# A change to a kernel

A Trainium2 kernel in raw Bass. Each change is traced through the code before it is run; then its result is given, and at the end why.

## The inputs

From the reference program:

~~~python
D_MODEL = 1024
BATCH = 1
SEQ = 256
DEPTH = 2
HEAD_DIM = 64
MIX_WIDTH = D_MODEL
DIFF_WIDTH = MIX_WIDTH // 2
DIFF_HEADS = DIFF_WIDTH // (2 * HEAD_DIM)
SWA_WIDTH = MIX_WIDTH - DIFF_WIDTH
SWA_Q_HEADS = SWA_WIDTH // HEAD_DIM
SWA_KV_HEADS = 2
SWA_GROUP = SWA_Q_HEADS // SWA_KV_HEADS
WINDOW = 128
BLOCK = 128
D_FF = ((8 * D_MODEL // 3 + 127) // 128) * 128
ROPE_THETA = 10000.0
ALPHA = (2.0 * DEPTH) ** 0.25
BETA = (8.0 * DEPTH) ** -0.25
LN_EPS = 1e-5
RMS_EPS = 1e-5
DQ = DIFF_HEADS * 2 * HEAD_DIM
DK = DIFF_HEADS * 2 * HEAD_DIM
DV = DIFF_HEADS * 2 * HEAD_DIM
SQ = SWA_Q_HEADS * HEAD_DIM
SK = SWA_KV_HEADS * HEAD_DIM
SV = SWA_KV_HEADS * HEAD_DIM
IN_COLS = DQ + DK + DV + SQ + SK + SV
CHUNK = 64
D_A = D_MODEL // 2
S5_H = 16
S5_G = D_A // S5_H
S5_P = 64
DT_MIN = 1e-3
DT_MAX = 1e-1
D_B = D_MODEL - D_A
POOL_WINDOWS = (2, 4, 8, 16)
POOL_GROUPS = len(POOL_WINDOWS)
POOL_C = D_B // POOL_GROUPS
SB_HEADS = 16
SB_HEAD_DIM = D_MODEL // SB_HEADS
TOP_K = 2
def setup_inputs(seed=0):
    out = dict(first_inputs(seed))
    for name, value in second_inputs(seed + 1).items():
        if name != "x":
            out[name + "_2"] = value
    return out
def setup_inputs(seed=0):
    import zlib
    import numpy as np
    out = dict(_drawn_inputs(seed))
    spreads = {}
    factors = {'swa_sink': 8.0,
     's5_lambda_re_2': 8.0,
     's5_b_im_2': 2.894,
     's5_c_re_2': 2.69,
     's5_c_im_2': 3.368,
     'ln_ffn_g_2': 3.963}
    for name, (base, spread) in spreads.items():
        noise = np.random.default_rng([zlib.crc32(name.encode()), seed]).standard_normal(out[name].shape)
        drawn = base * np.exp(spread * noise) if base else spread * noise
        out[name] = jnp.asarray(drawn.astype(out[name].dtype))
    for name, factor in factors.items():
        out[name] = (out[name] * factor).astype(out[name].dtype)
    return out
~~~

## The kernel

This version passes the check below. Parts that the changes do not touch are left out, as marked.

~~~python
import math
from contextlib import ExitStack, contextmanager
import numpy as np
import concourse.bass as bass
from concourse import mybir
ALU = mybir.AluOpType
ACT = mybir.ActivationFunctionType
F32 = mybir.dt.float32
F32R = mybir.dt.float32r
I32 = mybir.dt.int32
AX_X = mybir.AxisListType.X
P = 128
T = 256
TT = T // P
D = 1024
KD = D // P
DEPTH = 2
# ... lines 18 to 25 left out
HD = 64
SCALE = HD ** -0.5
# ... lines 28 to 30 left out
WINDOW = 128
# ... lines 32 to 44 left out
PAIRS = N_EXPERTS // 2
PAIR_ROUNDS = (PAIRS - 4) // 2
BEFORE_MOE = [2 * DEPTH * FF_UNITS + DEPTH * HYBRID_UNITS + S5_UNITS + PLE_UNITS]
BEFORE_MOE.append(BEFORE_MOE[0] + STICK_UNITS + PLE_UNITS)
N_UNITS = BEFORE_MOE[-1]
STREAM_AT = 16512
PLE = 256
G5, P5, H5 = 32, 64, 16
S5_TILES = G5 * P5 // P
CHUNK = 4
N_CHUNKS = T // CHUNK
POOL_COLS = P + 32
POOL_WINDOWS = (2, 4, 8, 16)
SLOTS = 64
ELSEWHERE = 4096.0
TWO_PI = 2.0 * math.pi
PI_IN = 3.1415925
ROUND = 1.5 * 2.0 ** 23
TP_HI = 6.28125
TP_MID = float(np.float32(TWO_PI - TP_HI) * 1.0)
TP_MID = math.floor((TWO_PI - TP_HI) * 2.0 ** 21) / 2.0 ** 21
TP_LO = TWO_PI - TP_HI - TP_MID
# ... lines 67 to 72 stand in the diff
C_FREQ, C_TIME, C_PAR, C_END = 0, 32, 288, 290
class Tally:
    def __init__(self, engine):
        self.engine, self.n, self.term = engine, {}, {}
    def __call__(self, sem, k=1):
        self.n[id(sem)] = self.n.get(id(sem), 0) + k
        return self.n[id(sem)] + self.term.get(id(sem), 0)
    def ahead(self, sem, k):
        return self.n.get(id(sem), 0) + k + self.term.get(id(sem), 0)
    @contextmanager
    def loop(self, rounds, per_round):
        start = {id(s): self.n.get(id(s), 0) for s, _ in per_round}
        before = dict(self.n)
        with self.engine.Fori(0, rounds) as i:
            self.term = {id(s): i * k for s, k in per_round}
            yield i
        for s, k in per_round:
            assert self.n.get(id(s), 0) - start[id(s)] == k, (s, k, self.n.get(id(s), 0) - start[id(s)])
            self.n[id(s)] = start[id(s)] + rounds * k
        for key, n in self.n.items():
            assert key in start or n == before.get(key), "a semaphore waited for, but not named"
        self.term = {}
def program(nc, a, out):
    with ExitStack() as ctx:
        def sb(name, shape, dt=F32):
            return ctx.enter_context(nc.sbuf_tensor(name, shape, dt))
        def bank(name):
            return ctx.enter_context(nc.psum_tensor(name, [P, 512], F32))
        def sem(name):
            return ctx.enter_context(nc.semaphore(name))
        raw = [sb(f"raw{i}", [P, UNIT]) for i in range(RAW)]
        hi = [sb(f"w_hi{i}", [P, UNIT], F32R) for i in range(RAW)]
        x = sb("x_rows", [P, TT, D])
        xt_hi = sb("xt_hi", [P, KD, T], F32R)
        xt_lo = sb("xt_lo", [P, KD, T], F32R)
        gate_h = sb("gate_h", [P, 2, TT, HALF])
        gate_act, h = gate_h[:, 0], gate_h[:, 1]
        ht_hi = sb("ht_hi", [P, 2, T], F32R)
        ht_lo = sb("ht_lo", [P, 2, T], F32R)
        ln_gb = sb("ln_gb", [P, 2, D])
        ident = sb("ident", [P, P])
        stats = sb("stats", [P, TT, 2, 6])
        moments = sb("moments", [P, TT, 2])
        rstd = sb("rstd", [P, TT, 1])
        minus_half = sb("minus_half", [P, 4])
        cst = sb("cst", [P, C_END])
        masks = sb("masks", [P, 2 * TT * HD + TT * T])
        rope = masks[:, 0:2 * TT * HD].rearrange("p (a t d) -> p a t d", a=2, t=TT)
        swa_mask = masks[:, 2 * TT * HD:2 * TT * HD + TT * T].rearrange("p (t c) -> p t c", t=TT)
        causal = sb("causal", [P, P + 1])
        gates = sb("gates", [P, TT, N_EXPERTS])
        small = sb("small", [P, 384])
        params = sb("params", [P, 1064])
        pool_w = sb("pool_w", [P, 4, P])
        rw_hi = sb("rw_hi", [P, KD, N_EXPERTS], F32R)
        rw_lo = sb("rw_lo", [P, KD, N_EXPERTS], F32R)
        before = sb("before", [P, N_EXPERTS, N_EXPERTS])
        half_pi = sb("half_pi", [P, 1])
        position = sb("position", [P, TT], I32)
        work = nc.alloc_sbuf_tensor_at("work", [P, 14336], F32, offset=WORK_AT)
        slot_mem = nc.alloc_sbuf_tensor_at("slot_mem", [P, 13600], F32R, offset=WORK_AT)
        lo = [nc.alloc_sbuf_tensor_at(f"w_lo{i}", [P, UNIT], F32R, offset=STREAM_AT + 4 * UNIT * i) for i in range(RAW)]
        late = [nc.alloc_sbuf_tensor_at(f"late{i}", [P, UNIT], F32, offset=STREAM_AT + 4 * UNIT * (RAW + i))
                for i in range(RAW)]
# ... lines 137 to 142 stand in the diff
        h_bank = [h_pair[0][:, t, :] for t in range(TT)]
        score = [h_pair[0], y_pair[1]]
        turn_pair = ctx.enter_context(nc.psum_tensor("turn", [P, TT, 512], F32))
        turn_bank = [turn_pair[:, t, :] for t in range(TT)]
        unit_loaded = [sem(f"unit_loaded{i}") for i in range(RAW)]
        hi_ready = sem("hi_ready")
        lo_ready = sem("lo_ready")
# ... lines 150 to 155 stand in the diff
        y_half = sem("y_half")
        gate_ready = sem("gate_ready")
        h_ready = sem("h_ready")
        h_turned = sem("h_turned")
        ht_hi_ready = sem("ht_hi_ready")
        ht_lo_ready = sem("ht_lo_ready")
        var_ready = sem("var_ready")
        rstd_ready = sem("rstd_ready")
        x_ready = sem("x_ready")
        x_turned = sem("x_turned")
        xt_hi_ready = sem("xt_hi_ready")
        xt_lo_ready = sem("xt_lo_ready")
        tile_taken = sem("tile_taken")
        dve_link = sem("dve_link")
        act_link = sem("act_link")
        pool_link = sem("pool_link")
        angles = sem("angles")
        sines = sem("sines")
        x_final = sem("x_final")
        stored = sem("stored")
        lam_sums = sem("lam_sums")
        lam_exps = sem("lam_exps")
# ... lines 178 to 259 left out
        spare = nc.alloc_sbuf_tensor_at("spare", [P, 2 * UNIT], F32, offset=SPARE_AT)
        xt_wide = nc.alloc_sbuf_tensor_at("xt_wide", [P, 2 * UNIT], F32, offset=STREAM_AT + 4 * (2 * RAW * UNIT + TT * D))
        ring = []
        for l, q in enumerate(BEFORE_MOE):
            ring.append([])
            for r in range(MOE_RING):
# ... lines 266 to 268 left out
                ring[l].append(nc.alloc_sbuf_tensor_at(f"wide{l}_{r}", [P, 2 * UNIT], F32, offset=STREAM_AT + 4 * UNIT * a0)
# ... lines 270 to 356 left out
        after = carve(work, 8192 + 8 * ROW, 2, ROW)
# ... lines 358 to 364 left out
        b_nat = masks[:, 2 * TT * HD:2 * TT * HD + 512].rearrange("p (r i h) -> p r i h", r=2, i=S5_TILES)
# ... lines 366 to 377 left out
        lam_in = carve(params, 0, DEPTH, 4, HD)
# ... lines 379 to 411 left out
        tri_ones = swa_mask[:, 0, :]
# ... lines 413 to 420 left out
        turned = carve(work, 6144, 4, 2 * SLOTS)
        ye_hi = carve(slot_mem, 6656, 2, 512)
        ye_lo = carve(slot_mem, 7680, 2, 512)
        spread = carve(slot_mem, 12800, 2, T)
        gate_of = carve(small, 100, 2, 1)
        xt_all = carve(work, 2048, KD, T)
        silu_all = carve(work, 4096, TT, D_EXPERT)
        he_all = carve(work, 5120, TT, D_EXPERT)
        turned_all = carve(work, 6144, 4, T)
        def peeled_splits(j):
            if j <= FF_PEELED:
                return 3 * j + 2 + j // 2, 3 * j + 3 + j // 2, 3 * j + 4 + j // 2 + 2 * (j == FF_PEELED)
            return 3 * j + 5, 3 * j + 6, 3 * j + 7
        @block.gpsimd
        def _(pool):
            seen = Tally(pool)
            def link(ins):
                ins.then_inc(pool_link, 1)
                pool.wait_ge(pool_link, seen(pool_link))
            def load(dst, src, to=const_loaded):
                pool.dma_start(dst, src, allow_slow_non_contiguous=True).then_inc(to, 16)
            def load_ln(g, b):
                load(ln_gb[:, 0, :], g.partition_broadcast(P), gb_loaded)
                load(ln_gb[:, 1, :], b.partition_broadcast(P), gb_loaded)
            pool.memset(ident[:, :], 0.0).then_inc(pool_link, 1)
            pool.wait_ge(pool_link, seen(pool_link))
            pool.affine_select(out=ident[:, :], in_=ident[:, :], compare_op=ALU.not_equal, fill=1.0, base=0,
                               pattern=[[-1, P]], channel_multiplier=1).then_inc(const_made, 1)
            pool.wait_ge(unit_loaded[2], 32)
            load(cst[:, :], a["constants"])
            load(position[:, :], a["positions"])
            load(params[:, 0:984], a["packed"])
            load_ln(a["ln_g"][0, 0], a["ln_b"][0, 0])
            pool.memset(minus_half[:, :], -0.5).then_inc(const_made, 1)
            pool.memset(half_pi[:, :], math.pi / 2).then_inc(const_made, 1)
            pool.memset(swa_mask[:, :, :], 0.0).then_inc(pool_link, 1)
            pool.memset(causal[:, 0:P], 0.0).then_inc(pool_link, 1)
            pool.memset(causal[:, P:P + 1], -FAR).then_inc(pool_link, 1)
            pool.memset(before[:, :, :], 1.0).then_inc(pool_link, 1)
            pool.wait_ge(pool_link, seen(pool_link, 4))
            pool.affine_select(out=swa_mask[:, 0, :], in_=swa_mask[:, 0, :], compare_op=ALU.is_ge, fill=FAR,
                               base=WINDOW, pattern=[[-1, T]], channel_multiplier=1).then_inc(const_made, 1)
            pool.affine_select(out=swa_mask[:, 1, :], in_=swa_mask[:, 1, :], compare_op=ALU.is_ge, fill=FAR,
                               base=WINDOW - P, pattern=[[1, T]], channel_multiplier=-1).then_inc(const_made, 1)
            pool.affine_select(out=causal[:, 0:P], in_=causal[:, 0:P], compare_op=ALU.is_gt, fill=FAR, base=0,
                               pattern=[[-1, P]], channel_multiplier=1).then_inc(const_made, 1)
            pool.affine_select(out=before[:, :, :], in_=before[:, :, :], compare_op=ALU.is_gt, fill=0.0, base=0,
                               pattern=[[1, N_EXPERTS], [-1, N_EXPERTS]], channel_multiplier=0).then_inc(const_made, 1)
            def split_low(first, last):
                for n in range(first, last):
                    pool.wait_ge(hi_ready, n + 1)
# ... lines 472 to 474 left out
            def ln_rstd():
                pool.wait_ge(const_made, 7)
                for t in range(TT):
                    pool.wait_ge(var_ready, seen(var_ready))
                    pool.tensor_tensor(rstd[:, t], moments[:, t, 1:2], minus_half[:, 0:1], ALU.pow).then_inc(rstd_ready, 1)
# ... lines 480 to 482 left out
            for l in range(DEPTH):
# ... lines 484 to 489 left out
                pool.tensor_tensor(srs, srs, minus_half[:, 0:1].broadcast_to([P, TT, DIFF_HEADS]), ALU.pow)\
# ... lines 491 to 510 left out
            link(pool.affine_select(out=tri_ones[:, 0:P], in_=tri_ones[:, 0:P], compare_op=ALU.is_ge, fill=0.0,
                                    base=0, pattern=[[1, P]], channel_multiplier=-1))
            pool.affine_select(out=tri_ones[:, 0:P], in_=tri_ones[:, 0:P], compare_op=ALU.not_equal,
                               fill=-ELSEWHERE, base=0, pattern=[[-1, P]], channel_multiplier=1)\
                .then_inc(const_made, 1)
# ... lines 516 to 534 left out
        def _(pe):
# ... lines 536 to 551 left out
            def turn_block(t, b, bank_, src):
                for k in range(4):
                    mm = pe.transpose(turn_bank[bank_][:, k * P:(k + 1) * P],
                                      src[:, t, (4 * b + k) * P:(4 * b + k + 1) * P], ident[:, :])
# ... lines 556 to 563 left out
            def turn_pair(r, get):
                if r >= 2:
                    pe.wait_ge(col_ready, seen(col_ready))
                for m in range(2):
                    for t in range(TT):
                        mm = pe.transpose(turn_bank[r % 2][:, m * T + t * P:m * T + (t + 1) * P], get(2 * r + m, t),
                                          ident[:, :])
# ... lines 571 to 615 left out
            def turn_h(p=False):
# ... lines 617 to 620 left out
                for k in range(2):
                    for t in range(TT):
                        mm = pe.transpose(turn_bank[0][:, k * T + t * P:k * T + (t + 1) * P], h[:, t, k * P:(k + 1) * P],
                                          ident[:, :])
                mm.then_inc(h_turned, 1)
            def turn_half(t, bank_):
                pe.wait_ge(h_ready, seen(h_ready))
                for k in range(2):
                    mm = pe.transpose(bank_[:, k * P:(k + 1) * P], h[:, t, k * P:(k + 1) * P], ident[:, :])
# ... lines 630 to 645 left out
            def s5_weights(j, at):
# ... lines 647 to 661 left out
                else:
# ... lines 663 to 667 left out
                    for q in range(4):
                        mm = pe.transpose(turn_bank[1][:, q * P:(q + 1) * P],
                                          b_w[:, ri, q].rearrange("p k f -> p (k f)"), ident[:, :])
                    mm.then_inc(win_turned, 1)
            def gated(ready, beside=None):
                peeled = FF_PEELED if beside is None else FF_STEPS - 2
                def step(j):
                    if beside is not None:
                        beside(j, 0)
                    tile(h_bank, half=first_half)
# ... lines 678 to 683 left out
                first_tile(h_bank, half=first_half, second=lambda: turn_x(1, ready=ready))
# ... lines 685 to 696 left out
                for u in range(2):
                    gate_up.append(unit(4))
                    mm = four(h_bank[0][:, :], gate_up[u], u, 0)
# ... lines 700 to 710 left out
                for u in range(2):
                    four(h_bank[1][:, :], gate_up[u], u, 1).then_inc(unit_used, 1)
                half_down(before, 1, 1, False, False).then_inc(unit_used, 1)
                turn_half(1, h_bank[0])
                turn_x(0)
                pe.wait_ge(ht_lo_ready, seen(ht_lo_ready))
                half_down(final, 1, 0, False, True).then_inc(y_half, 1)
                half_down(final, 1, 1, False, True).then_inc(unit_used, 1)
            def hybrid(l):
                def scores(i):
                    t = i % 2
                    k_tile = i // 2 if i < 8 else 4 + (i - 8) // 4
                    if i >= 2:
                        pe.wait_ge(exp_ready, 16 * l + i - 1)
                    if i == 1:
                        pe.wait_ge(tile_taken, seen(tile_taken, TT))
                    if i == 8:
                        pe.wait_ge(col_ready, seen(col_ready, 2))
                    for c in range(2):
                        rows = slice(HD * c, HD * c + HD)
                        mm = pe.matmul(score[t][:, c, 0:T], qt1[rows, i // 2, t * P:(t + 1) * P], kt1[rows, k_tile, :],
# ... lines 732 to 739 stand in the diff
                        pe.wait_ge(col_ready, seen.ahead(col_ready, 2))
                    if i < 8:
                        pe.wait_ge(prob_ready, 8 * l + i + 1)
                    else:
                        pe.wait_ge(exp_ready, 16 * l + i + 1)
                    for c in range(1 if i < 8 else 2):
                        src = p1[:, i % 2] if i < 8 else e1[:, i % 2, c]
                        for kt_ in range(2):
                            mm = pe.transpose(turn_bank[i % 2][:, c * T + kt_ * P:c * T + (kt_ + 1) * P],
                                              src[:, kt_ * P:(kt_ + 1) * P], ident[:, :])
                    mm.then_inc(prob_turned, 1)
                def pv(i):
                    t = i % 2
                    if i == 0:
                        pe.wait_ge(tile_taken, seen(tile_taken, TT))
                    if i < 8:
                        pe.wait_ge(pt_ready, seen(pt_ready))
                    else:
                        pe.wait_ge(swa_pt, 8 * l + i - 7)
                    if i in (8, 9):
                        pe.wait_ge(diff_read, TT * l + t + 1)
                    for c in range(1 if i < 8 else 2):
                        if i < 8:
                            cols = slice((i // 2) * P, (i // 2 + 1) * P)
                            dst = y_bank[t][0][:, cols]
                        else:
                            head = 2 * ((i - 8) // 2) + c
                            dst = y_bank[t][0][:, head * HD:(head + 1) * HD]
                            kv = head // (SWA_Q // 2)
                            cols = slice(512 + kv * HD, 512 + (kv + 1) * HD)
# ... lines 770 to 800 left out
                pe.wait_ge(mix_ready, seen(mix_ready))
                turn_block(0, 0, 0, mix)
                pv(15)
                pe.wait_ge(mix_ready, seen(mix_ready))
                turn_block(1, 0, 1, mix)
                pe.wait_ge(xt_lo_ready, seen(xt_lo_ready))
                part(0, 0)
                pe.wait_ge(swa_out, seen(swa_out))
                turn_block(0, 1, 0, mix)
                part(0, 1)
                pe.wait_ge(xt_lo_ready, seen(xt_lo_ready))
                pe.wait_ge(swa_out, seen(swa_out))
                turn_block(1, 1, 1, mix)
                pe.wait_ge(xt_lo_ready, seen(xt_lo_ready))
                part(0, 2)
                part(0, 3)
                pe.wait_ge(xt_lo_ready, seen(xt_lo_ready))
                second_tile(part)
            def stick_breaking():
                banks = [y_bank[t][c] for t in range(TT) for c in range(2)]
                def scores(p):
                    if p >= 1:
# ... lines 823 to 832 stand in the diff
                                           kt2[rows, p, k * P:(k + 1) * P], start=k < t, stop=True)
                    mm.then_inc(scores_ready, 1)
                def turn(p):
                    pe.wait_ge(w_ready, p + 1)
                    for c in range(2):
                        for n, at in enumerate((0, P + 1, 2 * P + 1)):
                            mm = pe.transpose(turn_bank[c][:, n * P:(n + 1) * P], taken[:, p % 2, c, at:at + P], ident[:, :])
                    mm.then_inc(prob_turned, 1)
                def pv(p):
                    if p == 0:
                        pe.wait_ge(tile_taken, seen(tile_taken, 2 * TT))
                    pe.wait_ge(pt_ready, seen(pt_ready))
                    for k in range(2):
                        for c in range(2):
                            head = 2 * p + c
                            at = (p % 2) * T + k * P
                            mm = pe.matmul(banks[p // 2][HD * c:HD * c + HD, at:(p % 2 + 1) * T],
                                           v2[:, k, head * HD:(head + 1) * HD], wt2[:, p % 2, c, 2 * k * P:(k + 2) * P],
                                           start=k == 0, stop=k == 1)
                    mm.then_inc(pv_done, 1)
                for j in range(6):
                    if j == 5:
# ... lines 855 to 882 left out
            def s5_and_pool():
# ... lines 884 to 896 left out
                def states(c):
# ... lines 898 to 902 left out
                    for q in range(4):
                        for ri in range(2):
                            at = (4 * ri + q) * N_CHUNKS
                            mm = pe.matmul(h_bank[c % 2][:, at:at + N_CHUNKS], w_in[:, c, ri, q, :], u_s[:, c, q, :],
                                           start=True, stop=True)
                    mm.then_inc(bu_ready, 1)
                def window_means():
                    pe.wait_ge(row_ready, seen(row_ready, TT))
                    pe.wait_ge(pool_loaded, 16 * 2)
                    for g in range(4):
                        bank_, base = y_bank[g // 2][0], (g % 2) * T
                        rows = [v[:, g * P:(g + 1) * P] for v in ab_row]
                        mm = pe.matmul(bank_[:, base:base + P + 16], rows[0], pool_mat[:, g, 16:POOL_COLS], start=g % 2 == 0,
# ... lines 916 to 918 left out
                        pe.matmul(bank_[:, base + P:base + P + 16], rows[1], pool_mat[:, g, 0:16], start=False, stop=False)
                        mm = pe.matmul(bank_[:, base + P + 16:base + T], rows[1], pool_mat[:, g, 32:P + 16], start=False,
# ... lines 921 to 944 left out
                def gate(w, first, last):
                    for k in range(first, last):
                        pe.wait_ge(xt_lo_ready, seen(xt_lo_ready))
                        for m in range(4):
                            mm = mm3(pe, h_bank[m // 2][:, (m % 2) * T:(m % 2 + 1) * T],
# ... lines 950 to 997 left out
            def before_experts(l):
                def route(t):
                    pe.wait_ge(xt_lo_ready, seen(xt_lo_ready, 2))
                    for k in range(KD):
                        mm = mm3(pe, h_bank[t][:, 0:N_EXPERTS], xt_part(k, t), (rw_hi[:, k, :], rw_lo[:, k, :]),
# ... lines 1003 to 1022 left out
                for at, left, t, start, stop in products:
                    mm = pe.matmul(h_bank[0][:, at * N_EXPERTS:(at + 1) * N_EXPERTS], left, chosen[:, t], start=start,
# ... lines 1025 to 1033 left out
                gather(l, 0, 1, h_bank[1])
# ... lines 1035 to 1053 left out
            def gathered_experts(l):
                gate_bank, up_bank, xe_bank, side_bank = h_bank[0], h_bank[1], turn_bank[0], turn_bank[1]
                def half(b):
                    return slice(SLOTS * b, SLOTS * b + SLOTS)
# ... lines 1058 to 1069 left out
                def turn_weighted(p):
                    pe.wait_ge(weighted_ready[l], seen(weighted_ready[l]))
                    for t in range(TT):
                        mm = pe.transpose(side_bank[:, t * P:(t + 1) * P], weighted[:, p, t, :], ident[:, :])
                        mm.then_inc((moe_used, weighted_turned)[t][l], 1)
                def turn_pair_of(release):
                    pe.wait_ge(he_ready[l], seen(he_ready[l]))
                    for k in range(4):
                        mm = pe.transpose(gate_bank[:, k * P:(k + 1) * P], he[:, k * P:(k + 1) * P], ident[:, :])
# ... lines 1079 to 1134 left out
                pe.transpose(turn_bank[0][:, 0:P], ident[:, :], ident[:, :]).then_inc(moe_used[l], 1)
            def whole_experts(l):
                banks = [(h_bank[0], turn_bank[1]), (h_bank[1], turn_bank[0])]
                def weights(e, s, begun):
                    return (moe_half if e % 2 else moe_pair)(l, s, not begun)[e % 2]
                def expert(e, begun=True, last=False):
# ... lines 1141 to 1154 left out
                    for t in range(TT):
                        for k in range(4):
                            mm = pe.transpose(h_bank[k // 2][:, k % 2 * T + t * P:k % 2 * T + (t + 1) * P],
                                              he_all[:, t, k * P:(k + 1) * P], ident[:, :])
# ... lines 1159 to 1166 left out
                        for c in range(2):
                            for k in range(4):
                                mm = pe.matmul(y_bank[t][c][:, :], turned_all[:, k, t * P:(t + 1) * P],
                                               w[c][:, k, :], start=first and k == 0, stop=last and k == 3)
                                if odd and t == 1 and c == 1 and k == 0:
                                    mm.then_inc(moe_used[l], 1)
                            if t == 0 and last:
                                mm.then_inc(y_half, 1)
                    mm.then_inc(down_done[l], 1)
                for t in range(TT):
                    for k in range(KD):
                        mm = pe.transpose((h_bank + turn_bank)[k // 2][:, k % 2 * T + t * P:k % 2 * T + (t + 1) * P],
                                          x[:, t, k * P:(k + 1) * P], ident[:, :])
                mm.then_inc(x_turned_again[l], 1)
                pe.wait_ge(xt_again[l], 1)
                for e in range(2):
                    expert(e, begun=False)
                with seen.loop(N_EXPERTS // 2 - 2, [(s, 32) for s in moe_loaded] + [(he_ready[l], 2), (turned_ready[l], 2)]):
                    for e in range(2):
                        expert(e)
                for e in range(2):
                    expert(e, last=e == 1)
# ... lines 1189 to 1195 stand in the diff
                gated(None if l == 0 else x_ready)
                hybrid(l)
                gated(x_ready, beside=s5_weights if l == DEPTH - 1 else None)
            for l in range(DEPTH):
                (s5_and_pool, stick_breaking)[l]()
                before_experts(l)
                experts(l)
                if l < DEPTH - 1:
                    turn_x(0)
        @block.scalar
        def _(act):
            seen = Tally(act)
            n = [0]
            def link(ins):
                ins.then_inc(act_link, 1)
                act.wait_ge(act_link, seen(act_link))
            base = [0]
            def split(times=1):
                for _ in range(times):
                    r = n[0] % RAW
                    act.wait_ge(unit_loaded[r], seen(unit_loaded[r], 32))
                    act.activation(hi[r][:, :], raw[r][:, :], ACT.Copy).then_inc(hi_ready, 1)
                    n[0] += 1
            def split_to(k):
                split(base[0] + k - n[0])
            def stage_done(units):
                seen(unit_used, base[0] + units - seen.n.get(id(unit_used), 0))
                base[0] += units
            def wait_units(k):
                act.wait_ge(unit_used, base[0] + k)
            def gated(aside=(), beside=None):
                def silu(t):
                    act.activation(gate_act[:, t], h_bank[t][:, 0:HALF], ACT.Silu).then_inc(gate_ready, 1)
# ... lines 1229 to 1283 left out
                high_half(1, h_bank[0])
# ... lines 1285 to 1300 left out
            def make_lambda():
                act.wait_ge(const_loaded, 16 * N_LOADS)
                act.wait_ge(const_made, 7)
                act.wait_ge(lam_sums, 1)
                act.activation(lam_e, lam_e, ACT.Exp).then_inc(lam_exps, 1)
            def make_rope():
                act.wait_ge(angles, seen(angles))
                act.activation(rope[:, 1], rope[:, 0], ACT.Sin).then_inc(act_link, 1)
                link(act.activation(rot[:, 0, 0:TT * HD].rearrange("p (t d) -> p t d", t=TT), rope[:, 0], ACT.Abs))
                act.wait_ge(act_link, seen(act_link))
                act.activation(rope[:, 0], rot[:, 0, 0:TT * HD].rearrange("p (t d) -> p t d", t=TT), ACT.Sin,
                               bias=half_pi[:, 0:1], scale=-1.0).then_inc(sines, 1)
            def hybrid(l):
# ... lines 1314 to 1322 left out
                def exps(i):
# ... lines 1324 to 1329 left out
                    for c in range(2):
                        head = i // 2 if i < 8 else 2 * ((i - 8) // 2) + c
                        neg, total = (neg_diff[:, b, c], diff_sum[:, b, c]) if i < 8 else (neg_swa[:, b], swa_sum[:, b])
                        ins = act.activation(e1[:, b, c], score[b][:, c, 0:T], ACT.Exp, bias=neg[:, head:head + 1],
# ... lines 1334 to 1352 left out
            def stick_breaking():
                base = 16 * DEPTH
                seen(scores_ready, base)
                seen(prob_turned, base)
                high_xt(1)
                def sigmoids(p):
# ... lines 1359 to 1362 left out
                    act.activation(left[:, b], score[0][:, :, 0:ROW], ACT.Sigmoid, scale=-SCALE).then_inc(left_ready, 1)
                    if p >= 2:
                        act.wait_ge(prob_turned, base + p - 1)
                    act.activation(taken[:, b], score[0][:, :, 0:ROW], ACT.Sigmoid, scale=SCALE).then_inc(taken_ready, 1)
# ... lines 1367 to 1369 left out
                def high_bank(b):
                    act.wait_ge(pv_done, base + 2 * b + 2)
# ... lines 1372 to 1410 left out
            def s5_outputs():
                act.wait_ge(zeros_made, 2)
                act.wait_ge(s5_loaded, 16 * 2)
                for g in range(2):
                    r = slice(P5 * g, P5 * g + P5)
# ... lines 1416 to 1418 left out
            def s5_weights(j, at):
# ... lines 1420 to 1422 left out
                if at == 1:
                    act.wait_ge(k_done, c + 1)
                    for q in range(4):
                        r = slice(32 * q, 32 * q + 32)
# ... lines 1427 to 1434 left out
            def s5_and_pool():
# ... lines 1436 to 1487 left out
                for b in range(2):
                    act.wait_ge(glu_done, b + 1)
                    act.activation(g5[:, 2 * b:2 * b + 2, :], h_bank[b][:, :].rearrange("p (m t) -> p m t", m=2),
# ... lines 1491 to 1501 left out
            def before_experts(l):
                def scores(t):
                    act.wait_ge(routed, seen(routed))
                    act.activation(r_s[:, t], h_bank[t][:, 0:N_EXPERTS], ACT.Sigmoid).then_inc(route_sig, 1)
# ... lines 1506 to 1520 left out
                copy_xe(l, 0, 1, h_bank[1])
# ... lines 1522 to 1541 left out
            def gathered_experts(l):
                def pair(p, next_=True):
                    act.wait_ge(gate_done[l], seen(gate_done[l]))
                    act.activation(silu, h_bank[0][:, :], ACT.Silu).then_inc(silu_ready[l], 1)
# ... lines 1546 to 1548 left out
                    act.activation(turned.rearrange("p k s -> p (k s)"), h_bank[0][:, :], ACT.Copy).then_inc(turned_ready[l], 1)
# ... lines 1550 to 1553 left out
                    for c, src in enumerate((h_bank[1], turn_bank[1])):
# ... lines 1555 to 1563 left out
            def whole_experts(l):
                act.wait_ge(x_turned_again[l], 1)
                for g, src in enumerate(h_bank + turn_bank):
                    ins = act.activation(xt_all[:, 2 * g:2 * g + 2, :], src[:, :].rearrange("p (k t) -> p k t", k=2), ACT.Copy)
                ins.then_inc(xt_again[l], 1)
                with seen.loop(N_EXPERTS, [(gate_done[l], 1), (he_turned[l], 1)]):
                    act.wait_ge(gate_done[l], seen(gate_done[l]))
                    for t, src in enumerate((h_bank[0], turn_bank[1])):
# ... lines 1572 to 1574 left out
                    for g in range(2):
                        ins = act.activation(turned_all[:, 2 * g:2 * g + 2, :],
                                             h_bank[g][:, :].rearrange("p (k t) -> p k t", k=2), ACT.Copy)
# ... lines 1578 to 1601 left out
        def _(dve):
# ... lines 1603 to 1607 left out
            base = [0]
# ... lines 1609 to 1615 left out
            def split_to(k):
                split(base[0] + k - n[0])
# ... lines 1618 to 1621 left out
            def wait_units(k):
                dve.wait_ge(unit_used, base[0] + k)
# ... lines 1624 to 1628 left out
            def low_half(t, bank_):
                dve.wait_ge(ht_hi_ready, seen(ht_hi_ready))
                at = (slice(None), slice(None), slice(t * P, (t + 1) * P))
                dve.tensor_tensor(ht_lo[at], bank_[:, 0:2 * P].rearrange("p (k c) -> p k c", k=2), ht_hi[at].bitcast(F32),
                                  ALU.subtract).then_inc(ht_lo_ready, 1)
            def gated(k, aside=(), looped=True):
                def product(t):
                    dve.wait_ge(gate_ready, seen(gate_ready))
                    dve.tensor_tensor(h[:, t], h_bank[t][:, HALF:2 * HALF], gate_act[:, t], ALU.mult).then_inc(h_ready, 1)
# ... lines 1638 to 1670 left out
                low_half(1, h_bank[0])
# ... lines 1672 to 1674 left out
                base[0] += FF_UNITS
            def matrix_norm(k, units, cols=(0, 1)):
# ... lines 1677 to 1679 left out
                base[0] += units
# ... lines 1681 to 1700 left out
            def low_block(t, b, bank_):
                dve.wait_ge(xt_hi_ready, seen(xt_hi_ready))
                at = (slice(None), slice(4 * b, 4 * b + 4), slice(t * P, (t + 1) * P))
                dve.tensor_tensor(xt_lo[at], turn_bank[bank_][:, :].rearrange("p (k t) -> p k t", k=4),
                                  xt_hi[at].bitcast(F32), ALU.subtract).then_inc(xt_lo_ready, 1)
            def low_xt(t):
                for b in range(2):
                    low_block(t, b, b)
            def reduce_angle(dst, src, whole):
                link(dve.tensor_scalar(whole, src, 1.0 / TWO_PI, ROUND, ALU.mult, ALU.add))
                link(dve.tensor_scalar(whole, whole, ROUND, None, ALU.subtract))
                for part, first in ((TP_HI, src), (TP_MID, dst), (TP_LO, dst)):
                    link(dve.scalar_tensor_tensor(out=dst, in0=whole, scalar=-part, in1=first, op0=ALU.mult, op1=ALU.add))
                return dve.tensor_scalar(dst, dst, PI_IN, -PI_IN, ALU.min, ALU.max)
            def make_lambda():
                dve.wait_ge(const_loaded, 16 * N_LOADS)
                prod = rot[:, 0, 0:DEPTH * 2 * HD].rearrange("p (l i d) -> p l i d", l=DEPTH, i=2)
                for l in range(DEPTH):
                    v = lam_in[:, l].rearrange("p (i j) d -> p j i d", j=2)
                    link(dve.tensor_tensor(prod[:, l], v[:, 0], v[:, 1], ALU.mult))
                dve.tensor_reduce(lam_e, prod, AX_X, ALU.add).then_inc(lam_sums, 1)
                dve.wait_ge(lam_exps, 1)
                for l in range(DEPTH):
                    link(dve.tensor_tensor(minus_lam[:, l:l + 1], lam_e[:, l, 1:2], lam_e[:, l, 0:1], ALU.subtract))
                    link(dve.tensor_scalar(minus_lam[:, l:l + 1], minus_lam[:, l:l + 1], lambda_init(l), None, ALU.subtract))
# ... lines 1726 to 1731 stand in the diff
                whole = rot[:, 1, 64:64 + TT * 32].rearrange("p (t f) -> p t f", t=TT)
                red = rot[:, 1, 128:128 + TT * 32].rearrange("p (t f) -> p t f", t=TT)
                for t in range(TT):
                    link(dve.tensor_scalar(ang[:, t], freq, pos[:, t:t + 1], None, ALU.mult))
                link(reduce_angle(red, ang, whole))
                link(dve.tensor_copy(rope[:, 0, :, 0:32], red))
                dve.tensor_copy(rope[:, 0, :, 32:64], red).then_inc(angles, 1)
                dve.wait_ge(sines, 1)
                link(dve.tensor_scalar(rope[:, 1, :, 0:32], rope[:, 1, :, 0:32], -1.0, None, ALU.mult))
            def rotate(l, j, t, src, heads, dsts):
                cos = rope[:, 0, t:t + 1, :].broadcast_to([P, heads, HD])
                sin = rope[:, 1, t:t + 1, :].broadcast_to([P, heads, HD])
                by_cos = rot[:, t, 0:heads * HD].rearrange("p (h d) -> p h d", h=heads)
                by_sin = h_bank[t][:, 0:heads * HD].rearrange("p (h d) -> p h d", h=heads)
                if j >= 1:
                    dve.wait_ge(row_ready, 4 * TT * l + TT * (j - 1) + t + 1)
                dve.tensor_tensor(by_sin[:, :, 0:32], src[:, :, 32:64], sin[:, :, 0:32], ALU.mult).then_inc(dve_link, 1)
                dve.tensor_tensor(by_sin[:, :, 32:64], src[:, :, 0:32], sin[:, :, 32:64], ALU.mult).then_inc(dve_link, 1)
                dve.tensor_tensor(by_cos, src, cos, ALU.mult).then_inc(tile_taken, 1)
                dve.wait_ge(dve_link, seen(dve_link, 2))
                dve.wait_ge(tile_taken, seen(tile_taken))
# ... lines 1753 to 1755 left out
            def hybrid(l):
# ... lines 1757 to 1775 left out
                def maxima(i):
                    b = i % 2
                    dve.wait_ge(scores_ready, seen(scores_ready))
                    s = score[b][:, :, 0:T]
                    if i < 8:
                        dve.tensor_reduce(neg_diff[:, b, :, i // 2], s, AX_X, ALU.max, negate=True).then_inc(neg_ready, 1)
                    else:
                        two = slice(2 * ((i - 8) // 2), 2 * ((i - 8) // 2) + 2)
                        link(dve.tensor_reduce(nmax[:, b], s, AX_X, ALU.max, negate=True))
                        dve.tensor_tensor(neg_swa[:, b, two], nmax[:, b], neg_sink[:, l, two], ALU.min)                            .then_inc(neg_ready, 1)
                def combine(i):
                    b, h = i % 2, slice(i // 2, i // 2 + 1)
# ... lines 1788 to 1842 left out
                for t in range(TT):
                    dve.wait_ge(pv_done, 16 * l + 15 + t)
                    dve.tensor_tensor(mix[:, t, 512:D].rearrange("p (h d) -> p h d", h=SWA_Q),
                                      y_bank[t][0][:, :].rearrange("p (h d) -> p h d", h=SWA_Q),
                                      each(swa_sum[:, t], SWA_Q, HD), ALU.mult).then_inc(swa_out, 1)
# ... lines 1848 to 1917 left out
            def s5_powers():
# ... lines 1919 to 1928 left out
                times(lam_pow_re[:, 1:2], lam_pow_im[:, 1:2], slice(0, 1), lam_pow_re[:, 0:1], lam_pow_im[:, 0:1], 1)
                times(lam_pow_re[:, 2:4], lam_pow_im[:, 2:4], slice(0, 2), lam_pow_re[:, 1:2], lam_pow_im[:, 1:2], 2)
                times(in_re[:, 1:4], in_im[:, 1:4], slice(0, 3), in_re[:, 0:1], in_im[:, 0:1], 3)
# ... lines 1932 to 1942 left out
            def out_weights(k):
# ... lines 1944 to 1951 left out
                for g in range(2):
                    r, cols = slice(P5 * g, P5 * g + P5), slice(H5 * g, H5 * g + H5)
# ... lines 1954 to 1962 left out
            def in_weights(c):
                if c > 0:
                    dve.wait_ge(win_turned, 2 * c)
                tiles = slice(4 * c, 4 * c + 4)
# ... lines 1967 to 1972 left out
                for g in range(2):
                    r, cols = slice(P5 * g, P5 * g + P5), slice(H5 * g, H5 * g + H5)
# ... lines 1975 to 1985 left out
            def s5_and_pool():
# ... lines 1987 to 2016 left out
                def scan(c, between=((), (), (), ())):
# ... lines 2018 to 2025 left out
                    bu = h_bank[c % 2][:, :].rearrange("p (r n) -> p r n", r=2)
# ... lines 2027 to 2072 left out
                for b in range(2):
                    two = slice(2 * b, 2 * b + 2)
# ... lines 2075 to 2085 left out
            def before_experts(l):
                low_xt(1)
                split_to(4)
                if l == 0:
                    dve.wait_ge(const_made, 8)
# ... lines 2091 to 2105 left out
                score = r_two[:, 7].rearrange("p (t g) -> p t g", t=TT)
# ... lines 2107 to 2116 left out
                for t in range(TT):
                    rank(score[:, t], t, N_GROUPS, r_grp[:, t])
# ... lines 2119 to 2136 left out
                dve.tensor_scalar(slot_of, h_bank[0][:, 0:TT * N_EXPERTS].rearrange("p (t e) -> p t e", t=TT), ELSEWHERE,
                                  None, ALU.add).then_inc(dve_link, 1)
                link(dve.tensor_reduce(most, h_bank[0][:, TT * N_EXPERTS:(TT + 1) * N_EXPERTS], AX_X, ALU.max))
# ... lines 2140 to 2144 left out
                for t in range(TT):
# ... lines 2146 to 2149 left out
                    for c in range(2):
                        at = slice(c * 512, (c + 1) * 512)
# ... lines 2152 to 2156 left out
                base[0] += PLE_UNITS
# ... lines 2158 to 2192 left out
            def gathered_experts(l):
                def pair(e, p, next_=True):
# ... lines 2195 to 2206 left out
                    dve.scalar_tensor_tensor(out=he, in0=h_bank[1][:, :], scalar=gate_of[:, p], in1=silu, op0=ALU.mult,
                                             op1=ALU.mult).then_inc(he_ready[l], 1)
                    if not next_ and l < DEPTH - 1:
                        split()
                    for c, src in enumerate((h_bank[1], turn_bank[1])):
                        dve.wait_ge(ye_high[l], seen(ye_high[l]))
                        dve.tensor_tensor(ye_lo[:, c, :], src[:, :], ye_hi[:, c, :].bitcast(F32), ALU.subtract)\
                            .then_inc(ye_ready[l], 1)
                for p in range(2):
                    pair(2 * p, p)
                with seen.loop(PAIR_ROUNDS, [(weighted_turned[l], 2), (spread_ready[l], 2), (silu_ready[l], 2),
                                             (up_done[l], 2), (ye_high[l], 4)]) as i:
                    for p in range(2):
                        pair(4 * i + (4 + 2 * p), p)
                pair(N_EXPERTS - 4, 0)
                pair(N_EXPERTS - 2, 1, next_=False)
            def whole_experts(l):
                dve.wait_ge(x_turned_again[l], 1)
                mix_input()
                with seen.loop(N_EXPERTS, [(silu_ready[l], 1), (up_done[l], 1)]) as e:
                    dve.wait_ge(silu_ready[l], seen(silu_ready[l]))
                    dve.wait_ge(up_done[l], seen(up_done[l]))
                    for t, up in enumerate((h_bank[1], turn_bank[0])):
# ... lines 2230 to 2235 stand in the diff
                gated(3 * l, aside=(make_lambda, make_angles) if l == 0 else ())
                hybrid(l)
                if l < DEPTH - 1:
                    gated(3 * l + 2, aside=(s5_parameters, s5_powers))
                else:
                    gated(3 * l + 2, aside=s5_asides(), looped=False)
            for l in range(DEPTH):
                (s5_and_pool, stick_breaking)[l]()
                before_experts(l)
                experts(l)
def lambda_init(l):
    return 0.8 - 0.6 * math.exp(-0.3 * l)
def constants():
    c = np.zeros((P, C_END), np.float32)
    c[:, C_FREQ:C_FREQ + 32] = np.power(np.float32(10000.0), -np.arange(0, HD, 2, dtype=np.float32) / np.float32(HD))
    c[:, C_TIME:C_TIME + T] = np.arange(T)
    for g in range(2):
        c[:, C_PAR + g] = (np.arange(P) // H5) % 2 == g
    return c
def window_matrices():
    token, time = np.arange(T)[:, None], np.arange(T)[None, :]
# ... lines 2257 to 2347 left out
~~~

## The check

Each version is built for the chip and then run in the instruction-level simulator with its race detector on. The run must end, and the outputs must be finite and agree with the reference within bounds. A version can fail by a data race, a semaphore race, a deadlock, NaN or inf, wrong values, a read of memory that it has not written, or a refusal by the build. The simulator fills memory that was never written with NaN and refuses most reads of bytes that still belong to an earlier tile.

## Change 1, to the kernel above

~~~diff
--- before.py
+++ after.py
@@ -67,6 +67,9 @@
 GELU_C = 2.0 * math.sqrt(2.0 / math.pi)
 ROW = 3 * P + 2
 WORK_AT = 171968
+IDENT_AT = 155776
+MASKS_AT = 157664
+CAUSAL_AT = 160736
 SPARE_AT = WORK_AT + 4 * 8704
 XT_LO_AT = STREAM_AT + 4 * (2 * RAW * UNIT + TT * D + KD * T)
 HT_AT = XT_LO_AT + 4 * (KD * T + 2 * TT * HALF)
@@ -137,6 +140,10 @@
         pooled_t = nc.alloc_sbuf_tensor_at("pooled_t", [P, 4, T], F32, offset=XT_LO_AT)
         pool_rows = nc.alloc_sbuf_tensor_at("pool_rows", [P, TT, 512], F32, offset=HT_AT)
         overflow = sb("overflow", [P, 1], I32)
+        late_far = sb("late_far", [P, P + 2], F32R)
+        ident_r = nc.alloc_sbuf_tensor_at("ident_r", [P, P], F32R, offset=IDENT_AT)
+        swa_far = nc.alloc_sbuf_tensor_at("swa_far", [P, TT, T], F32R, offset=MASKS_AT + 8 * TT * HD)
+        causal_far = nc.alloc_sbuf_tensor_at("causal_far", [P, P + 2], F32R, offset=CAUSAL_AT)
         y_pair, h_pair = ([ctx.enter_context(nc.psum_tensor(name, [P, TT, 512], F32)) for name in names]
                           for names in (("y0", "y1"), ("hh",)))
         y_bank = [[y_pair[c][:, t, :] for c in range(2)] for t in range(TT)]
@@ -150,6 +157,8 @@
         unit_used = sem("unit_used")
         const_loaded = sem("const_loaded")
         const_made = sem("const_made")
+        ident_made = sem("ident_made")
+        masks_ready = sem("masks_ready")
         gb_loaded = sem("gb_loaded")
         x_loaded = [sem(f"x_loaded{t}") for t in range(TT)]
         first_half = sem("first_half")
@@ -732,8 +741,9 @@
                                        start=True, stop=i < 8)
                     if i >= 8:
                         other = slice((1 - t) * P, (2 - t) * P)
+                        pe.wait_ge(masks_ready, 6)
                         for c in range(2):
-                            mm = pe.matmul(score[t][:, c, other], ident[:, :], swa_mask[:, t, other], start=False, stop=True)
+                            mm = pe.matmul(score[t][:, c, other], ident_r[:, :], swa_far[:, t, other], start=False, stop=True)
                     mm.then_inc(scores_ready, 1)
                 def turn(i):
                     if i == 0:
@@ -823,10 +833,14 @@
                         pe.wait_ge(taken_ready, p)
                     if p == 1:
                         pe.wait_ge(col_ready, seen(col_ready, 2))
-                    for at, t, k in ((0, 0, 0), (P + 1, 1, 0), (2 * P + 1, 1, 1)):
+                    for at, t, k in ((0, 0, 0), (2 * P + 1, 1, 1), (P + 1, 1, 0)):
                         if k == t:
                             for c in range(2):
-                                pe.matmul(h_bank[c][:, at:at + P + 1], ident[:, :], causal[:, :], start=True, stop=False)
+                                if t == 0:
+                                    pe.matmul(h_bank[c][:, 0:P + 2], ident_r[:, :], causal_far[:, :], start=True, stop=False)
+                                else:
+                                    pe.matmul(h_bank[c][:, at - 1:at + P + 1], ident_r[:, :], late_far[:, :], start=True,
+                                              stop=False)
                         for c in range(2):
                             rows = slice(HD * c, HD * c + HD)
                             mm = pe.matmul(h_bank[c][:, at:at + P], qt2[rows, p, t * P:(t + 1) * P],
@@ -1189,7 +1203,7 @@
                 pe.wait_ge(down_done[l], N_EXPERTS)
                 pe.transpose(turn_bank[0][:, 0:P], ident[:, :], ident[:, :]).then_inc(moe_used[l], 1)
                 pe.transpose(turn_bank[0][:, 0:P], ident[:, :], ident[:, :]).then_inc(moe_out, 1)
-            pe.wait_ge(const_made, 1)
+            pe.wait_ge(ident_made, 1)
             pe.wait_ge(x_loaded[0], 16)
             turn_x(0, ready=None)
             for l in range(DEPTH):
@@ -1726,6 +1740,14 @@
                     link(dve.tensor_scalar(sub_g[:, l], sub_g[:, l], 1.0 - lambda_init(l), None, ALU.mult))
                 link(dve.tensor_scalar(neg_sink, sink, -1.0, None, ALU.mult))
             def make_angles():
+                dve.wait_ge(const_made, 7)
+                dve.tensor_copy(late_far[:, 0:1], minus_half[:, 0:1]).then_inc(masks_ready, 1)
+                dve.tensor_copy(late_far[:, 1:P + 2], causal[:, :]).then_inc(masks_ready, 1)
+                dve.tensor_copy(causal_far[:, P + 1:P + 2], minus_half[:, 0:1]).then_inc(masks_ready, 1)
+                dve.tensor_copy(causal_far[:, 0:P + 1], causal[:, :]).then_inc(masks_ready, 1)
+                for t in range(TT):
+                    other = slice((1 - t) * P, (2 - t) * P)
+                    dve.tensor_copy(swa_far[:, t, other], swa_mask[:, t, other]).then_inc(masks_ready, 1)
                 pos = small[:, 52:54]
                 link(dve.tensor_copy(pos, position[:, :]))
                 ang = rot[:, 1, 0:TT * 32].rearrange("p (t f) -> p t f", t=TT)
@@ -2230,6 +2252,8 @@
                         ins = dve.scalar_tensor_tensor(out=he_all[:, t], in0=up[:, :], scalar=column(gates, t, e),
                                                        in1=silu_all[:, t], op0=ALU.mult, op1=ALU.mult)
                     ins.then_inc(he_ready[l], 1)
+            dve.wait_ge(const_made, 1)
+            dve.tensor_copy(ident_r[:, :], ident[:, :]).then_inc(ident_made, 1)
             low_xt(0)
             split_to(2)
             for l in range(DEPTH):
~~~

### Trace

1. Hunks in order.
 - Constants: IDENT_AT 155776, MASKS_AT 157664, CAUSAL_AT 160736.
 - Allocations: `late_far` [P,130] F32R is new memory. `ident_r`, `swa_far` and `causal_far` are F32R names at fixed offsets, meant to lie over `ident`, `swa_mask` and `causal`.
 - Semaphores: `ident_made`, `masks_ready`.
 - PE `hybrid` scores: the mask product uses `ident_r` and `swa_far`, after a wait for 6.
 - PE `stick_breaking` scores: block order becomes 0, 2P+1, P+1, and mask products are 130 columns wide.
 - PE start: waits `ident_made` in place of `const_made`.
 - DVE `make_angles`: six copies. DVE start: one copy into `ident_r`.

2. Do the fixed offsets really cover the old tensors? The stream starts at 16512. From `raw` and `hi` to `ident` come 2·RAW·UNIT·4 bytes, then x 8192, xt_hi 8192, xt_lo 8192, gate_h 4096 (HALF is 256, since two halves fill a 512-column bank), ht_hi 2048, ht_lo 2048 and ln_gb 8192, together 40960. 155776 − 16512 − 40960 = 98304, so RAW·UNIT = 12288. `xt_wide`, 2·UNIT floats at xt_hi's place, matches xt_hi plus xt_lo with UNIT = 2048, and RAW is then 6, although RAW's own line is left out. From `ident`: 512 gives 156288; stats 96 gives 156384; moments, rstd and minus_half take 32 each in 32-byte steps, giving 156480; cst 1160 rounds to 1184 and gives 157664. That is MASKS_AT. masks is 768 floats, 3072 bytes, giving 160736, which is CAUSAL_AT. `swa_far` at MASKS_AT + 8·2·64 = +1024 bytes is float 256, where `swa_mask` starts. All three names agree with the old bytes.

3. `causal_far` has 130 columns where `causal` has 129. Whose bytes are the last four? `causal` takes 516 bytes, rounded to 544, so `gates` starts at 161280. `causal_far` ends at 160736 + 520 = 161256, inside the padding.

4. Is there room for `late_far` under WORK_AT = 171968? N_EXPERTS is not printed; 16 is taken, because 32 would make `before` 4096 bytes and already overrun `work`. From 161280: gates 128 → 161408; small 1536 → 162944; params 4256 → 167200; pool_w 2048 → 169248; rw_hi and rw_lo 1024 → 170272; before 1024 → 171296; half_pi and position 64 → 171360; overflow 32 → 171392. `late_far` 520, in 544, ends at 171936. That leaves 32 bytes. It fits provided no further allocation stands in left-out lines 178 to 259, which cannot be told from here. `work` itself ends at 229312, below 229376.

5. DVE start: `dve.wait_ge(const_made, 1)` then `tensor_copy(ident_r, ident)`. Who raises the first count? Pool's affine_select on `ident`; the next raises are memsets that Pool reaches only after `wait_ge(unit_loaded[2], 32)` and issuing several DMAs. Could one of those meet the wait for 1 first? They come later on Pool's queue, which the Trainium skill's PSUM page describes as strict FIFO; the GPSIMD page adds that each core takes its instructions in turn, and an instruction completes when all eight have finished it. The later memset's completion on all cores therefore follows the earlier select's.
 The copy has identical source and destination addresses, so no element is overwritten before it is read, even when two ports stream separate halves. Values 0 and 1 survive F32R. PE's printed transposes come after `pe.wait_ge(ident_made, 1)`. DVE waits for nothing from PE before the copy, and Pool's select needs nothing from DVE: no cycle.

6. `make_angles`: `dve.wait_ge(const_made, 7)`. Pool's raises are ident 1, minus_half 2, half_pi 3, two swa selects 5, causal 6, before 7. None waits for DVE, so it is reached.
 Copies: late_far column 0 from minus_half; late_far 1..129 from causal's 129 columns; causal_far column 129 from minus_half; causal_far 0..128 in place; swa_far[0, 128:256] and swa_far[1, 0:128] in place. Six increments, equal to the wait for 6.
 Is there a read of something just written by DVE without a wait? The second copy reads `causal` and the fourth rewrites it. That is a read followed by a write with no wait between; the fourth copy itself reads exactly the same view of `causal` and rewrites it in place. No copy reads another's output. `minus_half` is -0.5 and finite. Every column of both 130-wide tensors is written.
 Are the copies in a repeated loop? The same function raises `angles` and waits `sines` for the constant 1, so it is traced as a single pass.

7. `hybrid` at i = 8: t = 0, `other` is 128:256. The QK product covers 0:256 with start=True, stop=False; the mask product adds at 128:256 with start=False, so its bits are set and it accumulates. `swa_far[:, 0, 128:256]` was written under that name. At i = 9, t = 1, `other` is 0:128, also written. i = 15 is the same as i = 9. The width of 128 is even, both operands are F32R in SBUF, and the output is fp32 in one bank. At l = 1 the wait is already met. The aside runs in the first `gated` on DVE, before DVE's own `hybrid(0)`, so the wait at i = 8 does not deadlock.

8. `stick_breaking`: does widening corrupt a neighbour? For each bank c at p = 0:
 - at = 0: mask start=True writes 0..129; column 128 gets -FAR, 129 gets -0.5. QK with start=False adds on 0..127.
 - at = 257: mask start=True clears bits only, data stays, and writes 256..385. Column 256 gets -0.5, 257..384 the causal triangle, 385 gets -FAR. QK adds on 257..384.
 - at = 129, k = 0 < t = 1: QK start=True writes 129..256, overwriting both stray -0.5 columns.
 With the old order the mask at 256 would have spoiled the last column of the middle block; the new order closes that. ROW = 386 reads 0..385, all holding their old meaning. The last product is now (P+1) with c = 1, and `mm.then_inc(scores_ready, 1)` hangs on it. The PSUM page says matmul writes land in issue order, so it still stands for all. A middle p and the last repeat this with the same handshakes.
 Output starts 0 and 256 and width 130 are even, inside a 512-column bank.
 `causal_far` and `late_far` need the first four of the six copies: PE already passed `masks_ready` ≥ 6 in `hybrid`, earlier in its program.

9. Values: the masks are large constants, and the one-hot stationary passes them through; rounding FAR to F32R does not matter to a saturated sigmoid or an exponent of a far-off score. FAR's line is left out.

10. Later writers of these bytes include Pool's `tri_ones` memset of swa_mask[:, 0, :], its selects on columns 0:128, and the load of `b_nat`, which covers 512 floats there. DVE's in-place copies precede PE's masked products through `masks_ready`, so whatever orders those writers behind PE's reads also orders them behind DVE. Those ordering lines are partly left out; the change adds no later reader.

11. Weighing: no fault was met. The riskiest new access is the 130-column mask at 256, whose stray column is closed by the order `(0, 0, 0), (2 * P + 1, 1, 1), (P + 1, 1, 0)`. The residual doubt is the 32-byte margin below WORK_AT with allocations unseen. The forecast is a pass.

Verdict before the run: it passes the check (chance of passing: 88 in 100).

### Result

The version read memory that it had not written, or went out of bounds.

~~~text
RuntimeError: Attempt to read data for sbuf tensor ident (id: 25) accessed memory that's potentially conflicting with
  - ident_r_65 (line 144, 
~~~

## Trying a fix

The message names `ident` (id 25) as the tensor read and `ident_r_65`, line 144, as the conflicting one; it is cut there, so the reader is not named. The added `dve.tensor_copy(ident_r[:, :], ident[:, :])` leaves the identity's bytes belonging to `ident_r`. PE is released by that copy's `ident_made` and at once runs `turn_x(0, ready=None)`, whose transposes likely read `ident[:, :]`, as all printed ones do. The address is right, but the name is no longer the bytes' owner. A repair must let every fp32 transpose read through `ident_r`. A second identity needs 512 bytes, more than step 4's 32. One PE-local binding covers every PE reader. `causal` and the copied halves of `swa_mask` show no later read before a rewrite in printed lines.

~~~diff
--- before.py
+++ after.py
@@ -543,4 +543,5 @@
         @block.tensor
         def _(pe):
+            ident = ident_r[:, :].bitcast(F32)
             seen = Tally(pe)
             n = [0]
~~~

All PE functions then read the identity through its last writer's name, at the same address, the transposes as F32, after the existing wait for `ident_made`; zeros and ones are unchanged. No memory or semaphore count is added. The risks are the in-place copies themselves, should the simulator refuse their own reads, a left-out reader of the old names outside PE, and faults in the masked products that the early stop hid. These leave a moderate chance of failure. Chance of passing: 75 in 100.

The patched version passed the check.

The run confirms that reading through `ident_r` ends the refusal, with the in-place copies accepted; it does not show which PE read of `ident` was refused (not run on a chip). The patch only quiets the check: address, values and order are unchanged. Nothing of the change is given up. "At once" is false: `pe.wait_ge(x_loaded[0], 16)` intervenes; `turn_x`'s body was guessed. "Must" is too strong: separate storage would also cure if 512 bytes were found. The 32 bytes of step 4 rest on an assumed N_EXPERTS and on left-out lines. Rewriting each transpose would do.

## Why change 1 failed

The rule comes from the check: bytes belong to the name that last wrote them, and most reads under another name are refused. Before the change one name both wrote and read the identity, so no such read arose. The objection is the checker's alone: a chip would find the same address and the values 0 and 1, and the added semaphore orders the copy before the transposes (not run).

The trace in hindsight. Step 5 stopped short. It says "PE's printed transposes come after `pe.wait_ge(ident_made, 1)`" and closes on order and values, yet under the check that order is what exposes them. Step 2 had already shown that the two names coincide. Searching for readers under the old name would have found `ident[:, :]` in `turn_block`, `turn_pair`, `turn_h` and the tail `pe.transpose(turn_bank[0][:, 0:P], ident[:, :], ident[:, :])`.

Step 10 asks only how later writers of the mask bytes are ordered. Which later reads still use an old name was asked neither there nor for `ident`, whose existing readers were the ones broken. Step 11's "no fault was met" and its forecast of a pass fall with this, and the doubt it kept, the 32-byte margin, is not what the run reported. The address sums of steps 2 and 3 hold, and so does step 8's account of columns and bank. The patched version keeps the allocations of the change and passed.

To carry over. When a change writes a second tensor name over bytes already in use, list every read of them under either name and check that, when it runs, the same name wrote those bytes last. Correct order and identical values do not satisfy a checker that tracks which name owns the bytes.
